# Scheduling of the ACT engine's high-part weight conversion in the two feed-forward up phases

A Trainium2 kernel in raw Bass, reviewed for correctness before it was run.

## The reference

~~~python
import jax, jax.numpy as jnp
from jax import lax
import numpy as np
import math
D_MODEL = 1024
BATCH = 1
SEQ = 512
DEPTH = 1
N_META = 16
FOURIER_GROUPS = 4
FOURIER_GROUP_DIM = 128
FOURIER_WIDTH = FOURIER_GROUPS * FOURIER_GROUP_DIM
CONV_HEADS = 8
CONV_HEAD_DIM = 64
CONV_WIDTH = CONV_HEADS * CONV_HEAD_DIM
CONV_TAPS = 3
N_BRANCHES = 2
D_FF = 2816
RMS_EPS = 1e-6
IN_COLS = FOURIER_WIDTH + 3 * CONV_WIDTH + N_BRANCHES * D_MODEL
def rmsnorm(x, g):
    xf = x.astype(jnp.float32)
    var = jnp.mean(xf * xf, axis=-1, keepdims=True)
    return (xf * lax.rsqrt(var + RMS_EPS) * g.astype(jnp.float32)).astype(x.dtype)
def centred_dwconv(x, w, b):
    half = CONV_TAPS // 2
    L = x.shape[1]
    xp = jnp.pad(x, ((0, 0), (half, half), (0, 0)))
    y = b
    for k in range(CONV_TAPS):
        y = y + xp[:, k:k + L] * w[k]
    return y
def fourier_mix(u):
    bn, L, _ = u.shape
    ug = u.astype(jnp.float32).reshape(bn, L, FOURIER_GROUPS, FOURIER_GROUP_DIM)
    f = jnp.fft.fft2(ug, axes=(1, 3), norm="ortho").real
    return f.reshape(bn, L, FOURIER_WIDTH).astype(u.dtype)
def first_inputs(seed: int = 0) -> dict:
    key = jax.random.key(seed)
    ks = jax.random.split(key, 20)
    f32 = jnp.float32
    def normal(k, shape, fan_in):
        return jax.random.normal(k, shape, f32) * (fan_in ** -0.5)
    def gain(k, shape):
        return 1.0 + 0.02 * jax.random.normal(k, shape, f32)
    def bias(k, shape):
        return 0.01 * jax.random.normal(k, shape, f32)
    return {
        "x": jax.random.normal(ks[0], (BATCH, SEQ, D_MODEL), f32),
        "meta_tokens": jax.random.normal(ks[1], (N_META, D_MODEL), f32),
        "g_mix_pre": gain(ks[2], (DEPTH, D_MODEL)),
        "w_in": normal(ks[3], (DEPTH, D_MODEL, IN_COLS), D_MODEL),
        "b_gates": bias(ks[4], (DEPTH, N_BRANCHES * D_MODEL)),
        "w_fourier": normal(ks[5], (DEPTH, FOURIER_WIDTH, D_MODEL), FOURIER_WIDTH),
        "conv_w_mix": normal(ks[6], (DEPTH, CONV_TAPS, CONV_WIDTH), CONV_TAPS),
        "conv_b_mix": bias(ks[7], (DEPTH, CONV_WIDTH)),
        "w_conv_out": normal(ks[8], (DEPTH, CONV_WIDTH, D_MODEL), CONV_WIDTH),
        "w_out": normal(ks[9], (DEPTH, D_MODEL, D_MODEL), D_MODEL),
        "g_mix_post": gain(ks[10], (DEPTH, D_MODEL)),
        "g_ffn_pre": gain(ks[11], (DEPTH, D_MODEL)),
        "w_up": normal(ks[12], (DEPTH, D_MODEL, 2 * D_FF), D_MODEL),
        "conv_w_ffn": normal(ks[13], (DEPTH, CONV_TAPS, 2 * D_FF), CONV_TAPS),
        "conv_b_ffn": bias(ks[14], (DEPTH, 2 * D_FF)),
        "w_down": normal(ks[15], (DEPTH, D_FF, D_MODEL), D_FF),
        "g_ffn_post": gain(ks[16], (DEPTH, D_MODEL)),
    }
def first_block(x, meta_tokens, g_mix_pre, w_in, b_gates, w_fourier, conv_w_mix, conv_b_mix,
              w_conv_out, w_out, g_mix_post, g_ffn_pre, w_up, conv_w_ffn, conv_b_ffn,
              w_down, g_ffn_post):
    bn = x.shape[0]
    meta = jnp.broadcast_to(meta_tokens[None].astype(x.dtype), (bn, N_META, D_MODEL))
    h_res = jnp.concatenate([meta, x], axis=1)
    L = h_res.shape[1]
    splits = [FOURIER_WIDTH,
              FOURIER_WIDTH + CONV_WIDTH,
              FOURIER_WIDTH + 2 * CONV_WIDTH,
              FOURIER_WIDTH + 3 * CONV_WIDTH]
    for l in range(DEPTH):
        h = rmsnorm(h_res, g_mix_pre[l])
        proj = h @ w_in[l]
        u_a, c_g, b_g, v_b, gate_logits = jnp.split(proj, splits, axis=-1)
        y_a = fourier_mix(u_a) @ w_fourier[l]
        conv_in = c_g * v_b
        y_b = (b_g * centred_dwconv(conv_in, conv_w_mix[l], conv_b_mix[l])) @ w_conv_out[l]
        gates = jax.nn.sigmoid((gate_logits + b_gates[l]).reshape(bn, L, N_BRANCHES, D_MODEL))
        merged = gates[:, :, 0] * y_a + gates[:, :, 1] * y_b
        mix_out = merged @ w_out[l]
        h_res = h_res + rmsnorm(mix_out, g_mix_post[l])
        h2 = rmsnorm(h_res, g_ffn_pre[l])
        up = centred_dwconv(h2 @ w_up[l], conv_w_ffn[l], conv_b_ffn[l])
        a, v = jnp.split(up, 2, axis=-1)
        ffn_out = (jax.nn.gelu(a) * v) @ w_down[l]
        h_res = h_res + rmsnorm(ffn_out, g_ffn_post[l])
    return h_res[:, N_META:]
DILATED_PATTERNS = ((128, 1), (512, 4), (2048, 16))
N_GROUPS = len(DILATED_PATTERNS)
HEADS_PER_GROUP = 4
N_HEADS_A = N_GROUPS * HEADS_PER_GROUP
HEAD_DIM = 128
QKV_WIDTH = N_HEADS_A * HEAD_DIM
ATTN_OUT = HEADS_PER_GROUP * HEAD_DIM
CONV_DIM = D_MODEL
CONV_WIDTH_2 = 31
FFN_CONV_WIDTH = 3
N_BUCKETS = 32
MAX_DISTANCE = 2048
IN_WIDTH = 3 * QKV_WIDTH + 2 * CONV_DIM + 2 * D_MODEL
LN_EPS = 1e-5
NEG_INF = -1e30
def rms_norm(x, g):
    xf = x.astype(jnp.float32)
    y = xf * lax.rsqrt(jnp.mean(xf * xf, axis=-1, keepdims=True) + RMS_EPS)
    return (y * g.astype(jnp.float32)).astype(x.dtype)
def layer_norm(x, g, b):
    xf = x.astype(jnp.float32)
    mu = jnp.mean(xf, axis=-1, keepdims=True)
    xc = xf - mu
    var = jnp.mean(xc * xc, axis=-1, keepdims=True)
    y = xc * lax.rsqrt(var + LN_EPS) * g.astype(jnp.float32) + b.astype(jnp.float32)
    return y.astype(x.dtype)
def causal_depthwise_conv(x, w, b):
    K, C = w.shape
    y = lax.conv_general_dilated(
        x, w[:, None, :].astype(x.dtype), window_strides=(1,), padding=[(K - 1, 0)],
        dimension_numbers=("NWC", "WIO", "NWC"), feature_group_count=C)
    return y + b.astype(x.dtype)
def t5_bucket(dist):
    max_exact = N_BUCKETS // 2
    is_small = dist < max_exact
    d = jnp.maximum(dist, 1).astype(jnp.float32)
    large = max_exact + (jnp.log(d / max_exact) / math.log(MAX_DISTANCE / max_exact)
                         * (N_BUCKETS - max_exact)).astype(jnp.int32)
    large = jnp.minimum(large, N_BUCKETS - 1)
    return jnp.where(is_small, dist, large)
def dilated_group_attention(q, k, v, bias_g, window, dilation):
    B, S, H, Dh = q.shape
    r = dilation
    span = window // dilation
    L = S // r
    nb = -(-L // span)
    Lp = nb * span
    def split(t):
        t = t.reshape(B, L, r, H, Dh).transpose(0, 2, 1, 3, 4)
        t = jnp.pad(t, ((0, 0), (0, 0), (0, Lp - L), (0, 0), (0, 0)))
        return t.reshape(B, r, nb, span, H, Dh)
    def band(t):
        prev = jnp.pad(t, ((0, 0), (0, 0), (1, 0), (0, 0), (0, 0), (0, 0)))[:, :, :-1]
        return jnp.concatenate([prev, t], axis=3)
    qb = split(q)
    kk = band(split(k))
    vv = band(split(v))
    s = jnp.einsum("brnqhd,brnkhd->brnhqk", qb, kk).astype(jnp.float32) * (Dh ** -0.5)
    qi = jnp.arange(span)[:, None]
    ki = jnp.arange(2 * span)[None, :]
    rel = qi + span - ki
    blk = jnp.arange(nb)[:, None, None]
    valid = (rel >= 0) & (rel <= span) & (blk * span + ki - span >= 0)
    bucket = t5_bucket(jnp.maximum(rel, 0) * r)
    bias = bias_g[bucket].astype(jnp.float32).transpose(2, 0, 1)
    s = jnp.where(valid[None, None, :, None], s + bias, NEG_INF)
    m = jnp.max(s, axis=-1)
    p = jnp.exp(s - m[..., None])
    l = jnp.sum(p, axis=-1)
    o = jnp.einsum("brnhqk,brnkhd->brnqhd", p, vv.astype(jnp.float32))
    m = jnp.swapaxes(m, -1, -2)
    l = jnp.swapaxes(l, -1, -2)
    o = o / l[..., None]
    def merge(t):
        t = t.reshape((B, r, Lp) + t.shape[4:])[:, :, :L]
        return jnp.swapaxes(t, 1, 2).reshape((B, S) + t.shape[3:])
    return merge(o), merge(m), merge(l)
def dilated_attention(q, k, v, rel_bias):
    outs, maxes, dens = [], [], []
    for g, (window, dilation) in enumerate(DILATED_PATTERNS):
        hs = slice(g * HEADS_PER_GROUP, (g + 1) * HEADS_PER_GROUP)
        o, m, l = dilated_group_attention(q[:, :, hs], k[:, :, hs], v[:, :, hs],
                                          rel_bias[:, hs], window, dilation)
        outs.append(o); maxes.append(m); dens.append(l)
    o = jnp.stack(outs)
    m = jnp.stack(maxes)
    l = jnp.stack(dens)
    w = l * jnp.exp(m - jnp.max(m, axis=0, keepdims=True))
    return jnp.sum(w[..., None] * o, axis=0) / jnp.sum(w, axis=0)[..., None]
def second_inputs(seed: int = 0) -> dict:
    key = jax.random.key(seed)
    ks = jax.random.split(key, 24)
    f32 = jnp.float32
    nrm = lambda k, shape, scale: jax.random.normal(k, shape, f32) * scale
    gain = lambda k, shape: 1.0 + 0.05 * jax.random.normal(k, shape, f32)
    return {
        "x": jax.random.normal(ks[0], (BATCH, SEQ, D_MODEL), f32),
        "w_in": nrm(ks[1], (DEPTH, D_MODEL, IN_WIDTH), D_MODEL ** -0.5),
        "b_gate": nrm(ks[2], (DEPTH, 2 * D_MODEL), 0.02),
        "rel_bias": nrm(ks[3], (N_BUCKETS, N_HEADS_A), 0.5),
        "w_attn_out": nrm(ks[4], (DEPTH, ATTN_OUT, D_MODEL), ATTN_OUT ** -0.5),
        "conv_dw_w": nrm(ks[5], (DEPTH, CONV_WIDTH_2, CONV_DIM), CONV_WIDTH_2 ** -0.5),
        "conv_dw_b": nrm(ks[6], (DEPTH, CONV_DIM), 0.02),
        "conv_ln_g": gain(ks[7], (DEPTH, CONV_DIM)),
        "conv_ln_b": nrm(ks[8], (DEPTH, CONV_DIM), 0.02),
        "conv_pw_w": nrm(ks[9], (DEPTH, CONV_DIM, D_MODEL), CONV_DIM ** -0.5),
        "w_out": nrm(ks[10], (DEPTH, D_MODEL, D_MODEL), D_MODEL ** -0.5),
        "norm_mix_pre": gain(ks[11], (DEPTH, D_MODEL)),
        "norm_mix_post": gain(ks[12], (DEPTH, D_MODEL)),
        "norm_ffn_pre": gain(ks[13], (DEPTH, D_MODEL)),
        "norm_ffn_post": gain(ks[14], (DEPTH, D_MODEL)),
        "w_up": nrm(ks[15], (DEPTH, D_MODEL, 2 * D_FF), D_MODEL ** -0.5),
        "ffn_conv_w": nrm(ks[16], (DEPTH, FFN_CONV_WIDTH, 2 * D_FF), FFN_CONV_WIDTH ** -0.5),
        "ffn_conv_b": nrm(ks[17], (DEPTH, 2 * D_FF), 0.02),
        "w_down": nrm(ks[18], (DEPTH, D_FF, D_MODEL), D_FF ** -0.5),
    }
def second_block(x, w_in, b_gate, rel_bias, w_attn_out, conv_dw_w, conv_dw_b, conv_ln_g,
              conv_ln_b, conv_pw_w, w_out, norm_mix_pre, norm_mix_post, norm_ffn_pre,
              norm_ffn_post, w_up, ffn_conv_w, ffn_conv_b, w_down):
    B, S, D = x.shape
    for layer in range(DEPTH):
        h = rms_norm(x, norm_mix_pre[layer])
        proj = h @ w_in[layer].astype(h.dtype)
        q, k, v, glu_in, gates = jnp.split(
            proj, np.cumsum([QKV_WIDTH, QKV_WIDTH, QKV_WIDTH, 2 * CONV_DIM]).tolist(), axis=-1)
        q = q.reshape(B, S, N_HEADS_A, HEAD_DIM)
        k = k.reshape(B, S, N_HEADS_A, HEAD_DIM)
        v = v.reshape(B, S, N_HEADS_A, HEAD_DIM)
        a = dilated_attention(q, k, v, rel_bias).reshape(B, S, ATTN_OUT).astype(x.dtype)
        y_a = a @ w_attn_out[layer].astype(x.dtype)
        c_val, c_gate = jnp.split(glu_in, 2, axis=-1)
        c = c_val * jax.nn.sigmoid(c_gate)
        c = causal_depthwise_conv(c, conv_dw_w[layer], conv_dw_b[layer])
        c = jax.nn.silu(layer_norm(c, conv_ln_g[layer], conv_ln_b[layer]))
        y_c = c @ conv_pw_w[layer].astype(x.dtype)
        g = jax.nn.sigmoid(gates + b_gate[layer].astype(gates.dtype))
        g_a, g_c = jnp.split(g, 2, axis=-1)
        mixed = g_a * y_a + g_c * y_c
        out = mixed @ w_out[layer].astype(x.dtype)
        x = x + rms_norm(out, norm_mix_post[layer])
        h = rms_norm(x, norm_ffn_pre[layer])
        u = h @ w_up[layer].astype(h.dtype)
        u = causal_depthwise_conv(u, ffn_conv_w[layer], ffn_conv_b[layer])
        u_gate, u_val = jnp.split(u, 2, axis=-1)
        f = jax.nn.gelu(u_gate, approximate=True) * u_val
        y = f @ w_down[layer].astype(f.dtype)
        x = x + rms_norm(y, norm_ffn_post[layer])
    return x
def setup_inputs(seed=0):
    out = dict(first_inputs(seed))
    for name, value in second_inputs(seed + 1).items():
        if name != "x":
            out[name + "_2"] = value
    return out
def reference(
    x, meta_tokens, g_mix_pre, w_in, b_gates, w_fourier, conv_w_mix, conv_b_mix, w_conv_out,
    w_out, g_mix_post, g_ffn_pre, w_up, conv_w_ffn, conv_b_ffn, w_down, g_ffn_post, w_in_2,
    b_gate_2, rel_bias_2, w_attn_out_2, conv_dw_w_2, conv_dw_b_2, conv_ln_g_2, conv_ln_b_2,
    conv_pw_w_2, w_out_2, norm_mix_pre_2, norm_mix_post_2, norm_ffn_pre_2, norm_ffn_post_2,
    w_up_2, ffn_conv_w_2, ffn_conv_b_2, w_down_2,
):
    x = first_block(
        x, meta_tokens, g_mix_pre, w_in, b_gates, w_fourier, conv_w_mix, conv_b_mix, w_conv_out,
        w_out, g_mix_post, g_ffn_pre, w_up, conv_w_ffn, conv_b_ffn, w_down, g_ffn_post,
    )
    return second_block(
        x, w_in_2, b_gate_2, rel_bias_2, w_attn_out_2, conv_dw_w_2, conv_dw_b_2, conv_ln_g_2,
        conv_ln_b_2, conv_pw_w_2, w_out_2, norm_mix_pre_2, norm_mix_post_2, norm_ffn_pre_2,
        norm_ffn_post_2, w_up_2, ffn_conv_w_2, ffn_conv_b_2, w_down_2,
    )
_drawn_inputs = setup_inputs
def setup_inputs(seed=0):
    import zlib
    import numpy as np
    out = dict(_drawn_inputs(seed))
    spreads = {}
    factors = {'b_gates': 8.0,
     'conv_b_mix': 7.19,
     'g_mix_post': 3.018,
     'g_ffn_pre': 2.872,
     'conv_b_ffn': 5.981,
     'g_ffn_post': 14.79,
     'b_gate_2': 38.48,
     'conv_ln_b_2': 55.926,
     'ffn_conv_b_2': 23.197,
     'rel_bias_2': 3.258,
     'conv_dw_b_2': 31.187,
     'conv_ln_g_2': 23.206,
     'norm_mix_pre_2': 4.672,
     'norm_mix_post_2': 17.342,
     'norm_ffn_pre_2': 4.257,
     'norm_ffn_post_2': 19.8}
    for name, (base, spread) in spreads.items():
        noise = np.random.default_rng([zlib.crc32(name.encode()), seed]).standard_normal(out[name].shape)
        drawn = base * np.exp(spread * noise) if base else spread * noise
        out[name] = __import__('jax').numpy.asarray(drawn.astype(out[name].dtype))
    for name, factor in factors.items():
        out[name] = (out[name] * factor).astype(out[name].dtype)
    return out
~~~

## The kernel before

This version passed the check below.

Parts that the change does not touch are left out, as marked.

~~~python
from contextlib import ExitStack
import numpy as np
import concourse.bass as bass
from concourse import mybir
P = 128
D = 1024
KD = D // P
SEQ = 512
N_META = 16
L1 = N_META + SEQ
CUT = 12
N1 = L1 - CUT
H1 = N1 // 2
FW = 512
KF = FW // P
D_FF = 2816
KFF = D_FF // P
HALF1 = L1 // 2
ROWS = 89
RT = 3
HEADS = 4
GROUPS = ((128, 1), (512, 4), (2048, 16))
NG = len(GROUPS)
QB = SEQ // P
TAPS = 31
BUCKETS = 32
MAX_DISTANCE = 2048
RMS_EPS = 1e-6
LN_EPS = 1e-5
NEG_INF = -1e30
SCALE = float(P) ** -0.5
PIECE = KD * P
PHASES = (
# ... lines 34 to 43 left out
CHUNKS = _c
VECS = (("g_mix_pre", 8), ("b_gates", 16), ("conv_w_mix", 12), ("conv_b_mix", 4), ("g_mix_post", 8),
# ... lines 46 to 49 left out
VCOL = {}
# ... lines 51 to 54 left out
NV = _n
READY = {}
# ... lines 57 to 61 left out
SQ = {}
# ... lines 63 to 66 left out
SQP = {name: KD * n for n, name in enumerate(("pre1", "pre1f", "pre2", "pre2f"))}
CUT_AT = {"pre1": 0, "pre1f": 8, "pre2": 24, "pre2f": 40}
UPDATE_AT = {"post1": 0, "post1f": 16, "post2": 32}
HALF_TILES = {"post1": (4, 5, 6, 7), "post1f": (6, 7), "post2": (4, 5, 6, 7)}
HALF_AT = {"post1": 0, "post1f": 4, "post2": 6}
REMOVED_AFTER = {4: {-1: 0, 1: 1, 3: 2, 5: 3}, 2: {-1: 0, 5: 1}}
ADDED_AFTER = {4: {-1: 0, 2: 1, 3: 2, 5: 3}, 2: {-1: 0, 5: 1}}
NORMS = {"pre1": (L1 // 6, 6), "post1": (N1 // 6, 3), "pre1f": (N1 // 6, 6), "post1f": (P, 2), "pre2": (P, QB),
         "ln": (P, QB), "post2": (P, 2), "pre2f": (P, QB)}
NTH = {}
for _name in NORMS:
    for _h in (0, 1) if _name.startswith("post") else (None,):
        NTH[_name, _h] = len(NTH) + 1
SPREAD = {}
for _name, _h in NTH:
    if _h != 0:
        SPREAD[_name, _h] = len(SPREAD) + 1
SLOTS = 9 * HEADS + 16
V_FROM = (0, 10, 26)
QK_FROM = (4, 14, 20, 30)
GATES_FROM = 36
ATT_AT = (10, 20, 30, 40)
R = 4
TILE_BANK = [n % 4 if n < GATES_FROM else (2, 3, 0)[n % 3] for n in range(SLOTS)]
FREE_AT = [max([m + 1 for m in range(n) if TILE_BANK[m] == TILE_BANK[n]], default=n - 3) for n in range(SLOTS)]
LR = SEQ // R
NAT_AT = (3 * 256, 0, 256, 512)
RES_AT = 3 * 256 + P
PROBS_W = RES_AT + R * 256
TURNS = (((0, 0), (0, 1)), ((0, 2), (0, 3)), ((1, 0), (1, 1)), ((1, 2), (1, 3)))
def head_at(n, offset):
    return ATT_AT.index(n - offset) if n - offset in ATT_AT else None
def in_slot(n):
    for kind, starts, count in (("v", V_FROM, QB), ("qk", QK_FROM, 2 * NG)):
        for i, first in enumerate(starts):
            if first <= n < first + count:
                return kind, i, n - first
    return "gate", 0, n - GATES_FROM
TAPS_A_GLU = (2, 3)
TAPS_FROM = 3
TAPS_TO = [(KD - TAPS_FROM) * sum(TAPS_A_GLU)]
for _s in range(SLOTS):
    _taps = 4 if head_at(_s, 0) is not None or head_at(_s, 1) is not None else \
        5 if head_at(_s, 2) is not None or head_at(_s, 4) is not None or head_at(_s, 5) is not None or _s in (19, 29) else \
        7 if _s in (37, 38) else 6
    TAPS_TO.append(min(TAPS_TO[-1] + _taps, TAPS * KD))
CONV_AT = {min(n for n in range(SLOTS) if TAPS_TO[n] >= TAPS * (m + 1)): m for m in range(KD)}
assert list(CONV_AT.values()) == list(range(KD))
MEAN_AT = 43
SQUARED_AT = {MEAN_AT - 1: (0, 1), MEAN_AT: (2, 3, 4), MEAN_AT + 1: (5, 6, 7)}
CENTRED_AT = {MEAN_AT - 1: (0, 1, 2, 3, 4), MEAN_AT: (5, 6, 7)}
LN_AT = MEAN_AT + 5
assert LN_AT + 4 <= SLOTS
MEAN_BANK = 1
TURNED_AT = (5, 8)
TOGETHER = KFF - 3
BIAS_W = 384
STAT = 4
SUMS_AT = 496
SLOTS_W = 4
PAIRS_OF = {"u": (0, 3, 1, 0), "up1": (3, 0, 1, 3, 0, 1, 2, 3, 0, 1, 2, 3),
            "glu": (0, 1, 2, 3, 5, 6, 7, 4), "up2": (0, 1, 2, 3, 5, 6, 7, 4, 0, 1, 2, 3)}
KEPT = {"up1": 2, "glu": 3, "up2": 5}
LO_AHEAD = {1: 6, 2: 7, 3: 8, 4: 9, 6: 10, 7: 11, 8: 12, 9: 13, 10: 14, 11: 15, 13: 16, 14: 17, 15: 18}
HI_AHEAD = {1: (7, 8), 2: (9, 10), 3: (11, 12), 4: (13,), 5: (14,)}
OUT_BANKS = {"out1": ((0, 1, 6, 7), (2, 3, 0, 1)), "out2": ((6, 7, 0, 1), (2, 3, 6, 7))}
BY_ACT = {"u": 3, "up1": 3, "glu": 0, "up2": 0}
FRONT_AT = {0: (0, 0), 1: (0, 1), 2: (1, 0), 3: (1, 1), 4: (2, None)}
FRONT_UNITS = ((0, (0, 1, 2)), (1, (0, 1, 2)), (0, (3,)), (1, (3,)), (0, (4,)), (1, (4,)), (2, (0, 1, 2, 3, 4)),
               (0, (5,)), (1, (5,)), (2, (5,)), (0, (6, 7)), (1, (6, 7)), (2, (6, 7)))
WARM = 9
def bucket_of(d):
    exact = BUCKETS // 2
    if d < exact:
        return d
    b = exact + int(np.float32(np.log(np.float32(d / exact))) / np.float32(np.log(MAX_DISTANCE / exact))
                    * np.float32(BUCKETS - exact))
    return min(b, BUCKETS - 1)
def bucket_runs(g):
    window, dilation = GROUPS[g]
    by = max(dilation // R, 1)
    runs = []
    for y in range(BIAS_W):
        d = 255 - y if g == 0 else R * (P - 1 - y)
        if d < 0 or d > window or d % dilation:
            continue
        b = bucket_of(d)
        if runs and runs[-1][0] == b:
            runs[-1][2] = y + 1
        else:
            runs.append([b, y, y + 1, by])
    return runs
def two_block_kernel(nc, x_in, w_in, vec_in, dftc_in, dftp_in, rel_in, gain_in, out):
    F32, F32R = mybir.dt.float32, mybir.dt.float32r
    ALU = mybir.AluOpType
    ACT = mybir.ActivationFunctionType
    AX = mybir.AxisListType
    ds = bass.ds
    with ExitStack() as ctx:
        def sem(name):
            return ctx.enter_context(nc.semaphore(name))
        at = [(nc.sbuf_base + 511) // 512 * 512]
        def put(name, shape, dt=F32, offset=None):
            size = int(np.prod(shape[1:])) * 4
            if offset is None:
                offset = at[0]
                at[0] += (size + 31) // 32 * 32
            assert offset + size <= nc.sbuf_usable_end, (name, offset + size)
            return nc.alloc_sbuf_tensor_at(name, list(shape), dt, offset=offset)
        raw_at = at[0]
# ... lines 177 to 268 left out
        ps = ctx.enter_context(nc.psum_tensor("ps", [P, 8, 512], F32))
        bias_dram = nc.dram_tensor("bias_rows_dram", [NG * HEADS, BIAS_W], F32, kind="Internal").ap()
        stats_dram = nc.dram_tensor("stats_dram", [2, SEQ, 2], F32, kind="Internal").ap()
        bias_copies = nc.dram_tensor("bias_copies_dram", [NG * HEADS, P, BIAS_W], F32, kind="Internal").ap()
# ... lines 273 to 346 left out
        def vec(name, n):
            return vecs[:, VCOL[name] + n:VCOL[name] + n + 1] if isinstance(n, int) else vecs[:, ds(n + VCOL[name], 1)]
        def halves(t):
            return t.rearrange("p (h n) -> p h n", h=2)
        def tile_psum(pair, two):
            return ps[:, 2 * pair:2 * pair + 2, 0:H1] if two else ps[:, pair, :]
        def stat(name, h=None):
            w, blocks = NORMS[name]
            if h is not None:
                return ps[:, STAT + h, 0:w * blocks]
            return ps[:, stat_bank(name), :] if blocks == QB else ps[:, STAT:STAT + 2, 0:w * blocks // 2]
# ... lines 358 to 365 left out
        def turn_blocks(t):
            out, at_ = [], 0
            for kind, i in TURNS[t]:
# ... lines 369 to 373 left out
                for n, (g, kb, src) in enumerate(pairs):
                    out.append((kind, i, g, kb, src, at_, n == 0, n == len(pairs) - 1))
                    at_ += P
            return out
# ... lines 378 to 408 left out
        def _(pool):
# ... lines 410 to 427 left out
            for g in range(NG):
                for bucket, y0, y1, by in bucket_runs(g):
                    n = len(range(y0, y1, by))
                    pool.tensor_copy(bias_rows[:, g, y0:y1:by], rel[:, g, bucket:bucket + 1].broadcast_to([HEADS, n])) \
                        .then_inc(bias_filled, 1)
            pool.wait_ge(bias_filled, sum(len(bucket_runs(g)) for g in range(NG)))
            for g in range(NG):
                pool.dma_start(bias_dram[g * HEADS:(g + 1) * HEADS, :], bias_rows[:, g, :]).then_inc(bias_stored, 16)
# ... lines 436 to 466 left out
        def _(pe):
            def three_passes(pair, slot, w_at, k, operand, spans, start, stop):
                hi_part, lo_part = operand
                cols = slice(w_at * P, (w_at + 1) * P)
                for n, (w, xx) in enumerate(((whi, hi_part), (whi, lo_part), (wlo, hi_part))):
                    for h, (a, b) in enumerate(spans):
                        bank = 2 * pair + h if len(spans) == 2 else pair
                        last = pe.matmul(ps[:, bank, 0:b - a], w[:, slot, cols], xx[:, k, a:b],
                                         start=start and n == 0, stop=stop and n == 2)
# ... lines 476 to 484 left out
            def product(pair, slot, w_at, kts, k0, operand, spans, start, stop, middle=None):
                for k in range(kts):
                    if middle is not None and k == kts // 2:
                        middle()
                    last = three_passes(pair, slot, w_at + k, k0 + k, operand, spans, start and k == 0,
                                        stop and k == kts - 1)
                return last
            def one_piece_tile(phase, n, s, pair, read, operand, spans, middle=None):
                pe.wait_ge(w_split, n + (C0[phase] + 1))
                pe.wait_ge(tile_read, read + T0[phase])
                product(pair, s, 0, KD, 0, operand, spans, True, True, middle).then_inc(w_used, 1)
            def warm_up():
                pe.wait_ge(set_up, 1)
                for n in range(WARM):
                    pe.matmul(ps[:, STAT + 1, 0:P], ones[:, :], ones[:, :], start=True, stop=True)
            def front_unit(p, k, spans):
                cols = slice(k * P, (k + 1) * P)
                def both(w, xx, start, stop):
                    for h, (a, b) in enumerate(spans):
                        last = pe.matmul(ps[:, 2 * PAIRS_OF["u"][p] + h, 0:b - a], w[:, p, cols], xx[:, k, a:b],
                                         start=start, stop=stop)
                    return last
# ... lines 507 to 510 left out
                if p == 0:
                    pe.wait_ge(x_hi, k + 1)
                both(whi, xh, k == 0, False)
                if p == 0:
                    pe.wait_ge(operand_ready, k + 1)
                both(whi, xl, False, False)
                if k == 0 and p < 2:
                    pe.wait_ge(front_lo, p + 1)
                elif k == 0 or k == KD // 2 and p < 2:
                    pe.wait_ge(w_split, p + 1)
                return both(wlo, xh, False, k == KD - 1)
            def front_tiles(spans):
                for p, ks in FRONT_UNITS:
# ... lines 524 to 548 left out
            def norm_tiles_by_halves(phase, operand, spans, ready, post, pre, row):
# ... lines 550 to 553 left out
                pe.wait_ge(w_split, C0[phase] + 1)
                pe.wait_ge(half_read, HALF_AT[post] + len(HALF_TILES[post]))
                for k in range(KD // 2):
                    pe.wait_ge(operand_ready, ready + k + 1)
# ... lines 558 to 587 left out
                for n in range(3, len(pairs)):
# ... lines 589 to 593 left out
                    if n == 3:
                        sum_channels(pre)
            def start_tiles(phase, operand, spans, ready, ahead, rotate, first=0):
                for p, ks in ((0, range(KD - 1)), (1, range(ahead)), (0, range(KD - 1, KD)), (1, range(ahead, KD))):
                    if not ks:
# ... lines 599 to 616 left out
            def out_tiles(phase, post, operand, row, spans, ready):
# ... lines 618 to 621 left out
                free = {(0, 0): (tile_read, T0[phase] + (3 if phase == "out1" else 2)), (0, 2): (tile_read, T0[phase] + 3), (1, 0): (tile_read, T0[phase] + 4),
                        (1, 2): (half_read, HALF_AT[post] + 1), (1, 3): (half_read, HALF_AT[post] + 2)}
                halved_tiles(phase, post, [(n, KD, 0, n - 4, True, True) for n in range(4, 8)], operand, spans,
                             OUT_BANKS[phase], free)
            def down_tiles(dn, post, f_name):
# ... lines 627 to 639 left out
                for c in range(2):
                    pe.wait_ge(w_split, C0[dn] + 18 + c + 1)
                    for k in range(KD):
                        for h in range(2):
                            last = half_passes(banks[h][0], 0, (18 + c) % 4, k, KD * c + k, (fh, fl), half2[h],
                                               c == 0 and k == 0, False)
                    last.then_inc(w_used, 1)
                steps = [(20, 6, 2 * KD, 0, False, True), (21, KD, 0, 1, True, False), (22, KD, KD, 1, False, False),
                         (23, 6, 2 * KD, 1, False, True)]
                halved_tiles(dn, post, steps, (fh, fl), half2, banks, {})
            def down_by_tokens():
# ... lines 651 to 686 left out
            def tiles_after_norm(phase, tiles, operand, spans, points=()):
                rotate = 4
                ends = (len(PAIRS_OF[phase]) // 4,) + points + (tiles // 4,)
                for n, (first, end) in enumerate(zip(ends, ends[1:])):
                    if n:
# ... lines 692 to 695 left out
            def sum_channels(name, h=None):
# ... lines 697 to 702 left out
                else:
                    pe.wait_ge(sq_used, 2 + SQ[name] + KD + len(HALF_TILES[name]) * h)
                if h == 0:
                    last = pe.matmul(ps[:, STAT, 0:w * blocks], ones[:, :], acc[:, 0:w * blocks], start=True, stop=True)
                else:
                    for b in range(blocks):
                        at_ = SUMS_AT + b
                        last = pe.matmul(ps[0:w, bank, at_:at_ + 1], acc[:, (first + b) * w:(first + b + 1) * w],
                                         ones[:, 0:1], start=True, stop=True)
                last.then_inc(sums_ready, 1)
            def spread_inverse(name, h=None):
                w, blocks = NORMS[name]
                pe.wait_ge(inv_ready, SPREAD[name, h])
                for b in range(blocks):
                    bank, at_ = (STAT + h, b * w) if h is not None else \
                        (stat_bank(name), b * w) if blocks == QB else (STAT + b // 3, b % 3 * w)
                    last = pe.matmul(ps[:, bank, at_:at_ + w], roots[0:w, 1, b:b + 1].broadcast_to([w, P]),
                                     ident[0:w, 0:w], start=True, stop=True)
                last.then_inc(spread_ready, 1)
            def half_piece_tiles(phase, piece, slot, tile, pair, operand, spans):
                pe.wait_ge(w_split, piece + (C0[phase] + 1))
                for a in range(2):
                    pe.wait_ge(tile_read, tile + (T0[phase] + a - 3))
                    last = product(pair + a, slot, 4 * a, 4, 0, operand, spans, True, True)
                last.then_inc(w_used, 1)
            def ffn(up, dn, operand, row, halves_, h_name, f_name, before, norm, after):
                norm_tiles_by_halves(up, operand, halves_, READY[h_name] - 2 * KD, before, norm, row)
                tiles_after_norm(up, 2 * KFF, operand, row, TURNED_AT if up == "up2" else ())
                if dn == "down1":
                    down_tiles(dn, after, f_name)
# ... lines 733 to 741 left out
            def channel_dft(p):
# ... lines 743 to 745 left out
                for r in range(RT):
                    for h in range(2):
                        even, odd = (folded[:, part, 2 * p + h, r * ROWS:(r + 1) * ROWS] for part in range(2))
                        both = ps[0:ROWS, STAT + r, 0:2 * P].rearrange("p (q h c) -> p h q c", q=2, h=2)[:, h]
                        pe.matmul(both, even, dftc[:, 0:P].rearrange("p (q c) -> p q c", q=2), start=True, stop=True)
                        c0 = 2 * P + half * h
                        last = pe.matmul(ps[0:ROWS, STAT + r, c0:c0 + half], odd, dftc[:, P:P + half],
                                         start=True, stop=True)
                last.then_inc(dft_rows, 1)
            def row_dft(p):
# ... lines 756 to 812 left out
            def nat_scores(j):
# ... lines 814 to 816 left out
                for i in range(QB):
                    k0, k1 = nat_keys(i)
                    bank, at_ = 4 + NAT_AT[i] // SEQ, NAT_AT[i] % SEQ
                    last = pe.matmul(ps[:, bank, at_:at_ + k1 - k0], qk[j % 2][:, 0, i * P:(i + 1) * P],
                                     qk[j % 2][:, NG, k0:k1], start=True, stop=True)
                last.then_inc(scores_ready, 1)
            def res_scores(j):
                if j:
                    pe.wait_ge(operand_ready, READY["h2"] + j)
                for r in range(R):
                    for g in (1, 2):
                        at_ = 256 * (r % 2) + P * (g - 1)
                        last = pe.matmul(ps[:, 6 + r // 2, at_:at_ + P], qk[j % 2][:, g, r * LR:(r + 1) * LR],
                                         qk[j % 2][:, NG + g, r * LR:(r + 1) * LR], start=True, stop=True)
                last.then_inc(scores_ready, 1)
            def turn_probs(j, t):
# ... lines 833 to 850 left out
            def mid_tile(n):
                if head_at(n, 7) is not None:
                    turn_probs(head_at(n, 7), 0)
                    turn_probs(head_at(n, 7), 1)
                if head_at(n, 8) is not None:
                    weigh_values(head_at(n, 8), 0)
                    weigh_values(head_at(n, 8), 1)
                    turn_probs(head_at(n, 8), 2)
                    turn_probs(head_at(n, 8), 3)
                if head_at(n, 9) is not None:
                    weigh_values(head_at(n, 9), 2)
                    weigh_values(head_at(n, 9), 3)
# ... lines 863 to 866 left out
            for n in range(SLOTS):
                if head_at(n, 1) is not None:
                    nat_scores(head_at(n, 1))
                    res_scores(head_at(n, 1))
                if n == MEAN_AT:
                    pe.wait_ge(mean_sum, 1)
                    pe.matmul(ps[:, MEAN_BANK, :], ones[:, :], acc[:, 0:SEQ], start=True, stop=True) \
                      .then_inc(mean_ready, 1)
                kind, i, at = in_slot(n)
# ... lines 876 to 891 left out
        def _(act):
# ... lines 893 to 917 left out
            def unscaled(phase, n, width):
                piece_used(phase, n)
                dst = ut[:, n, :] if phase == "u" else stage[:, n, 0:width] if n < 2 else tmp[:, n - 2, 0:width]
                pair = PAIRS_OF[phase][n]
                act.activation(halves(dst), ps[:, 2 * pair:2 * pair + 2, 0:width // 2], ACT.Identity) \
                   .then_inc(tile_read, 1)
# ... lines 924 to 934 left out
            def after_squares(name, phase, func):
                root(name)
                if func is not None:
                    act.preload_act_table(func)
                w_to_hi(phase, 0, 4 if phase == "u" else 5)
# ... lines 940 to 961 left out
            def half_tile(post, t, h, bank, dst, gain):
                tiles = HALF_TILES[post]
                i = tiles.index(t)
                n = SQ[post] + tiles[0] + len(tiles) * h + i
                w, blocks = NORMS[post]
                if h == 0:
                    act.wait_ge(half_done, HALF_AT[post] + i + 1)
                square(n, ps[:, bank, 0:w * blocks], sq[:, n % 2, 0:w * blocks])
                act.activation(dst[:, t, h * w * blocks:(h + 1) * w * blocks], ps[:, bank, 0:w * blocks], ACT.Identity,
                               scale=vec(gain, t)).then_inc(tile_read if h else half_read, 1)
            def cut_by_halves(post, pre, phase, func, gain, a, second_half, dst):
                w = NORMS[post][0] * NORMS[post][1]
                after = REMOVED_AFTER[len(HALF_TILES[post])]
                root(post, 0)
                for h in range(2):
                    for k in range(-1, KD):
                        if k >= 0:
                            if k == 0 and h == 0 and pre == "pre2":
                                act.wait_ge(w_used, C0["down1"] + 22)
                            act.wait_ge(res_ready, UPDATE_AT[post] + KD * h + k + 1)
                            act.activation(dst(k)[:, h * w:(h + 1) * w], res[:, k, a + h * w:a + (h + 1) * w],
                                           ACT.Identity, scale=vec(gain, k)).then_inc(x_hi, 1)
                        if h == 0 and k in after:
                            second_half(after[k])
                        if h == 0 and k in (2, 3, 5):
                            w_to_hi(phase, 0, (k - 1) // 2)
                    if h == 0:
                        root(post, 1)
                        w_to_hi(phase, 0, 3)
                squares_of_res(pre, phase, a, a + 2 * w)
                after_squares(pre, phase, func)
            def staged(phase, n, slot, src, dst, func=ACT.Identity):
                act.wait_ge(stage_free, n + (G0[phase] + 1))
                act.activation(dst, src, func).then_inc(tile_read, 1)
            def keep_turned(n):
                for t in range(2 * n, 2 * n + 2):
                    for h in range(2):
                        act.wait_ge(turned, 2 * t + h + 1)
                        act.activation(token_rows(t, h), ps[:, 4 + 2 * (t % 2) + h, :].rearrange("p (k c) -> p k c", c=P),
                                       ACT.Copy).then_inc(turned_kept, 1)
            def down_by_tokens():
                for n in range(3, KFF):
                    w_to_hi("down2", 0, n)
                for t in range(QB):
                    for h in range(2):
                        act.wait_ge(block_done, 2 * t + h + 1)
                        act.activation(squared[:, 2 * t + h, :], ps[:, 2 * t + h, :], ACT.Square,
                                       accum_out=token_sums[:, t, h:h + 1]).then_inc(block_summed, 1)
                    act.wait_ge(token_total_ready, t + 1)
                    act.activation(token_root[:, t:t + 1], token_total[:, t:t + 1], ACT.Sqrt, bias=small[:, 2:3],
                                   scale=1.0 / D).then_inc(token_root_ready, 1)
            def ffn(up, dn):
                unrolled = len(PAIRS_OF[up]) // 4
                def up_body(it):
                    for s in range(4):
                        if not isinstance(it, int):
                            w_to_hi(up, it, s + 3)
                        elif s % 2:
                            for n in HI_AHEAD.get(it * 2 + s // 2, ()):
                                w_to_hi(up, 0, n)
                        if s % 2:
                            act.wait_ge(a_ready, it * 2 + (s // 2 + 1 + KFF * (up == "up2")))
                            act.activation(work[:, 1, 0:SEQ], work[:, 0, 0:SEQ], ACT.Gelu_apprx_tanh) \
                               .then_inc(gelu_ready, 1)
                for it in range(unrolled):
                    up_body(it)
                ends = (unrolled,) + (TURNED_AT if up == "up2" else ()) + (KFF // 2,)
                for n, (first, end) in enumerate(zip(ends, ends[1:])):
                    if n:
                        keep_turned(n - 1)
                    with act.Fori(first, end) as it:
                        up_body(it)
                act.preload_act_table(ACT.Sqrt)
                if dn == "down2":
                    down_by_tokens()
                    return
                act.wait_ge(tile_read, T0[dn])
                post = "post1f"
                gain = "g_ffn_post"
                for m in range(6):
                    for c in range(3):
                        n = 3 * m + c
                        if c == 2:
                            piece_used(dn, n)
                            square(SQ[post] + m, tile_psum(m % 4, False), sq[:, m % 2, 0:SEQ])
                            act.activation(down[:, m, :], tile_psum(m % 4, False), ACT.Identity, scale=vec(gain, m)) \
                               .then_inc(tile_read, 1)
                        w_to_hi(dn, 0, n + 3)
                w_to_hi(dn, 0, 21)
                w_to_hi(dn, 0, 22)
                half_tile(post, 6, 0, 2, down, gain)
                w_to_hi(dn, 0, 23)
                half_tile(post, 7, 0, 6, down, gain)
            def second_down_half(dn, i):
                piece_used(dn, (20, 23)[i])
                half_tile("post1f", 6 + i, 1, (3, 7)[i], down, "g_ffn_post")
            def out_tile(phase, post, n, mix, gain):
                piece_used(phase, n)
                if phase == "out1":
                    pair = (n + 2) % 4
                    square(SQ[post] + n, tile_psum(pair, True), halves(sq[:, n % 2, 0:N1]))
                    act.activation(halves(mix[:, n, :]), tile_psum(pair, True), ACT.Identity, scale=vec(gain, n)) \
                       .then_inc(tile_read, 1)
                else:
                    square(SQ[post] + n, tile_psum(n % 4, False), sq[:, n % 2, 0:SEQ])
                    act.activation(mix[:, n, :], tile_psum(n % 4, False), ACT.Identity, scale=vec(gain, n)) \
                       .then_inc(tile_read, 1)
                w_to_hi(phase, 0, n + 3)
            def out_halves(phase, post, mix, gain):
                for n in range(4):
                    out_tile(phase, post, n, mix, gain)
# ... lines 1073 to 1108 left out
            with act.Fori(0, 2) as it:
                for s in range(4):
                    piece_used("branches1", it * 4 + s)
                    for a in range(2):
                        staged("branches1", it * 8 + (2 * s + a), a, tile_psum(2 - 2 * (s % 2) + a, True),
                               halves(stage[:, a, 0:N1]))
                    w_to_hi("branches1", it, s + 3)
# ... lines 1116 to 1157 left out
            def turned_probs(j, t):
                width = P * len(turn_blocks(t))
                act.wait_ge(probs_turned, 4 * j + t + 1)
                if 4 * j + t >= 2:
# ... lines 1162 to 1173 left out
            for n in range(SLOTS):
# ... lines 1175 to 1186 left out
                elif kind == "qk" and at % NG:
                    act.activation(qk[i % 2][:, at, :].rearrange("p (r l) -> p r l", r=R),
                                   tile_psum(TILE_BANK[n], False).rearrange("p (l r) -> p r l", r=R), ACT.Identity) \
                       .then_inc(tile_read, 1)
                elif kind == "qk":
                    act.activation(qk[i % 2][:, at, :], tile_psum(TILE_BANK[n], False), ACT.Identity) \
                       .then_inc(tile_read, 1)
                else:
                    act.activation(gates2[:, at, :], tile_psum(TILE_BANK[n], False), ACT.Sigmoid,
                                   bias=vec("b_gate_2", at)) \
                       .then_inc(tile_read, 1)
# ... lines 1198 to 1202 left out
                if n in CONV_AT:
                    conv_out(CONV_AT[n])
                if head_at(n, 9) is not None:
                    attention_hi(head_at(n, 9))
                if head_at(n, 0) is not None:
                    exps(head_at(n, 0), 0)
                if head_at(n, 1) is not None and head_at(n, 1) < HEADS - 1:
                    exps(head_at(n, 1), 1)
                if n == ATT_AT[-1] + 2:
                    exps(HEADS - 1, 1)
                if head_at(n, 4) is not None:
                    exp_shares(head_at(n, 4))
                if head_at(n, 5) is not None:
                    normalised(head_at(n, 5), 0)
                if head_at(n, 6) is not None:
                    normalised(head_at(n, 6), 1)
                for late in range(2):
                    if head_at(n, 6 + late) is not None:
                        turned_probs(head_at(n, 6 + late), 2 * late)
                        turned_probs(head_at(n, 6 + late), 2 * late + 1)
# ... lines 1223 to 1232 left out
            for n in range(4):
                piece_used("attnout", n)
                for a in range(2):
                    staged("attnout", 2 * n + a, a, tile_psum(2 * (n % 2) + a, False), stage[:, a, 2:2 + SEQ])
                w_to_hi("attnout", 0, n + 3)
            for n in range(KD):
                piece_used("pw", n)
                staged("pw", n, n % 2, tile_psum(n % 4, False), stage[:, n % 2, 2:2 + SEQ])
                w_to_hi("pw", 0, n + 3)
            act.preload_act_table(ACT.Sqrt)
# ... lines 1243 to 1248 left out
        def _(dve):
# ... lines 1250 to 1275 left out
            def add_half(post, i, h):
                tiles = HALF_TILES[post]
                n = SQ[post] + tiles[0] + len(tiles) * h + i
                w = NORMS[post][0] * NORMS[post][1]
                dve.wait_ge(sq_ready, n + 1)
# ... lines 1281 to 1328 left out
            def update_by_halves(post, pre, phase, src, a, gain, hi_part, lo_part):
                w = NORMS[post][0] * NORMS[post][1]
                after = ADDED_AFTER[len(HALF_TILES[post])]
                def lower(k, h):
                    c0, c1 = h * w, (h + 1) * w
# ... lines 1334 to 1357 left out
            def scaled(phase, n, slot, dst):
                dve.wait_ge(w_used, n + (C0[phase] + 1))
                dve.tensor_tensor(dst, tile_psum(slot, False), rstd[:, 0:SEQ], ALU.mult).then_inc(tile_read, 1)
            def scaled1(phase, n, slot, dst, by):
                dve.wait_ge(w_used, n + (C0[phase] + 1))
                dve.tensor_tensor(halves(dst), tile_psum(slot, True), halves(by), ALU.mult).then_inc(tile_read, 1)
            def two_taps_more(dst, src, at_, width, w, tile, tiles, last):
                step(dve.scalar_tensor_tensor(out=dst, in0=src(at_, width), scalar=vec(w, tile), in1=dst,
# ... lines 1366 to 1369 left out
            def down_by_tokens():
# ... lines 1371 to 1376 left out
                for t in range(QB):
# ... lines 1378 to 1386 left out
                    for h in range(2):
                        rows = token_rows(t, h)
                        dve.scalar_tensor_tensor(
                            out=rows, in0=gained[:, t % 2, h * SEQ:(h + 1) * SEQ].rearrange("p (k c) -> p k c", c=P),
                            scalar=token_inv[:, t:t + 1], in1=rows, op0=ALU.mult, op1=ALU.add).then_inc(out_ready, 1)
            def ffn(up, dn, off, w, b, name, f_name):
                def for_gelu(instruction):
                    instruction.then_inc(a_ready, 1)
                def two_pairs(it):
                    it_n = 4 * it if isinstance(it, int) else KFF
                    for h in range(2):
                        dve.wait_ge(operand_ready, it * 2 + (READY[f_name] - KFF + h))
                        for s in range(2):
                            n = 2 * h + s
                            if up == "up1" and it_n + n < BY_ACT[up]:
                                dve.wait_ge(tile_read, T0[up] + n + 1)
                                src = (tmp if h else stage)[:, s, 0:N1]
                                step(dve.tensor_tensor(stage[:, s, 0:N1], src, rstd[:, 0:N1], ALU.mult))
                                after_step()
                            elif up == "up1":
                                pair = PAIRS_OF[up][it_n + n] if it_n + n < len(PAIRS_OF[up]) else n
                                scaled1(up, it * 4 + n, pair, stage[:, s, 0:N1], rstd[:, 0:N1])
                            else:
                                bank = PAIRS_OF[up][it_n + n] if it_n + n < len(PAIRS_OF[up]) else n
                                scaled(up, it * 4 + n, bank, stage[:, s, 2:2 + SEQ])
                            if not isinstance(it, int):
                                w_to_lo(up, it, n + 3)
                            elif it_n + n in LO_AHEAD:
                                w_to_lo(up, 0, LO_AHEAD[it_n + n])
                            dve.wait_ge(tile_read, it * 4 + (T0[up] + n + 1))
                            row = work[:, 2 * s, 0:SEQ]
                            m = it * 2 + h
# ... lines 1419 to 1422 left out
                            two_taps_more(row, lambda a, n: stage[:, s, a:a + n], off, SEQ, w, m + s * KFF, 2 * KFF,
                                          for_gelu if s == 0 else step)
                        dve.wait_ge(gelu_ready, it * 2 + (h + 1 + KFF * (up == "up2")))
                        after_step()
                        step(dve.tensor_tensor(work[:, 3, 0:SEQ], work[:, 1, 0:SEQ], work[:, 2, 0:SEQ], ALU.mult))
# ... lines 1428 to 1432 left out
                        dve.tensor_tensor(f_lo, work[:, 3, 0:SEQ], f_hi.bitcast(F32), ALU.subtract) \
                           .then_inc(operand_ready, 1)
                dve.wait_ge(rstd_ready, 2 if up == "up1" else 5)
                first = len(PAIRS_OF[up]) // 4 + 1
                for it in range(first):
# ... lines 1438 to 1712 left out
            for n in range(SLOTS):
                t = TAPS_TO[n]
                if head_at(n, 5) is not None:
# ... lines 1716 to 1719 left out
                    share_factors(head_at(n, 5))
                waits = any(head_at(n, off) is not None for off in (0, 1, 9))
                before_lo = TAPS_TO[n + 1] if waits else (TAPS_TO[n] + TAPS_TO[n + 1]) // 2
                for tt in range(t, before_lo):
# ... lines 1724 to 1827 left out
def kernel(**inputs):
# ... lines 1829 to 1853 left out
    args = [nc.dram_tensor(name, v.shape, mybir.dt.from_np(v.dtype), kind="ExternalInput").ap()
            for name, v in arrays.items()]
    out = nc.dram_tensor("out_dram", (QB, P, D), mybir.dt.float32, kind="ExternalOutput").ap()
# ... lines 1857 to 1860 left out
~~~

## The change

The first trips of the up phases already convert weight pieces on ACT through the `HI_AHEAD` table, ahead of the tiles that consume them. This version unrolls one more trip on ACT, so the table covers trips 0 to 3 and reaches piece 18, matching the range of `LO_AHEAD` and the four unrolled trips on DVE. Piece 15 is now rounded before the sixth gelu instead of after it, which lets DVE's low part of that piece start sooner. The remaining trips keep the regular `s + 3` schedule inside `Fori`.

~~~diff
--- before.py
+++ after.py
@@ -127,9 +127,9 @@
 PAIRS_OF = {"u": (0, 3, 1, 0), "up1": (3, 0, 1, 3, 0, 1, 2, 3, 0, 1, 2, 3),
             "glu": (0, 1, 2, 3, 5, 6, 7, 4), "up2": (0, 1, 2, 3, 5, 6, 7, 4, 0, 1, 2, 3)}
 KEPT = {"up1": 2, "glu": 3, "up2": 5}
 LO_AHEAD = {1: 6, 2: 7, 3: 8, 4: 9, 6: 10, 7: 11, 8: 12, 9: 13, 10: 14, 11: 15, 13: 16, 14: 17, 15: 18}
-HI_AHEAD = {1: (7, 8), 2: (9, 10), 3: (11, 12), 4: (13,), 5: (14,)}
+HI_AHEAD = {1: (7, 8), 2: (9, 10), 3: (11, 12), 4: (13,), 5: (14, 15), 6: (16,), 7: (17, 18)}
 OUT_BANKS = {"out1": ((0, 1, 6, 7), (2, 3, 0, 1)), "out2": ((6, 7, 0, 1), (2, 3, 6, 7))}
 BY_ACT = {"u": 3, "up1": 3, "glu": 0, "up2": 0}
 FRONT_AT = {0: (0, 0), 1: (0, 1), 2: (1, 0), 3: (1, 1), 4: (2, None)}
 FRONT_UNITS = ((0, (0, 1, 2)), (1, (0, 1, 2)), (0, (3,)), (1, (3,)), (0, (4,)), (1, (4,)), (2, (0, 1, 2, 3, 4)),
@@ -1010,12 +1010,12 @@
                     act.wait_ge(token_total_ready, t + 1)
                     act.activation(token_root[:, t:t + 1], token_total[:, t:t + 1], ACT.Sqrt, bias=small[:, 2:3],
                                    scale=1.0 / D).then_inc(token_root_ready, 1)
             def ffn(up, dn):
-                unrolled = len(PAIRS_OF[up]) // 4
-                def up_body(it):
+                unrolled = len(PAIRS_OF[up]) // 4 + 1
+                def up_body(it, ahead=False):
                     for s in range(4):
-                        if not isinstance(it, int):
+                        if not ahead:
                             w_to_hi(up, it, s + 3)
                         elif s % 2:
                             for n in HI_AHEAD.get(it * 2 + s // 2, ()):
                                 w_to_hi(up, 0, n)
@@ -1023,9 +1023,9 @@
                             act.wait_ge(a_ready, it * 2 + (s // 2 + 1 + KFF * (up == "up2")))
                             act.activation(work[:, 1, 0:SEQ], work[:, 0, 0:SEQ], ACT.Gelu_apprx_tanh) \
                                .then_inc(gelu_ready, 1)
                 for it in range(unrolled):
-                    up_body(it)
+                    up_body(it, True)
                 ends = (unrolled,) + (TURNED_AT if up == "up2" else ()) + (KFF // 2,)
                 for n, (first, end) in enumerate(zip(ends, ends[1:])):
                     if n:
                         keep_turned(n - 1)
~~~

## The check

The check is the build for the chip, then a run in the instruction-level simulator with its race detector on. The run must end, and the outputs must be finite and agree with the reference within bounds. The ways it can end:

A. it passes
B. a data race: two accesses to the same memory (SBUF, PSUM or DRAM) that nothing orders, a PSUM bank conflict among them
C. a semaphore race: a wait that different increments can meet, or an increment or clear that is not ordered with a wait and can change what the wait sees
D. deadlock or hang: instructions wait on each other for ever, whether the build finds the cycle, the simulator stops, or the run times out
E. NaN or inf turns up in an output or on the way
F. wrong values: finite, but they differ from the reference by more than the check allows
G. a read of memory that was never written or still holds another tile's data, or an access out of bounds
H. the build refuses the kernel: no space, an operand or instruction that the hardware rules do not allow, or a check of the builder such as low-precision accumulation
I. the chip stops the program with an error

## The review, before the run

Only ACT's instruction order in `ffn` changes. PE, DVE and the load queues keep their code. The questions are coverage of the pieces, the waits ACT now meets earlier, and the loop bounds. The body of `w_to_hi` is not shown, so its waits are inferred from its callers.

**Coverage of pieces.**
- Both `PAIRS_OF["up1"]` and `PAIRS_OF["up2"]` have 12 entries, so `unrolled` goes from 3 to 4.
- The key is `it * 2 + s // 2` at odd `s`, so trips 0 to 3 visit keys 0 to 7.
- The table gives 7,8 / 9,10 / 11,12 / 13 / 14,15 / 16 / 17,18. That is 7 to 18, each once and in order.
- The loop's first conversion is `w_to_hi(up, 4, 3)`, piece 19. Before, the table ended at 14 and the loop began at 3·4+3 = 15. Neither version has a gap or a repeat.
- Count-based waits on hi pieces therefore see the same sequence.
- The tail is unchanged: trip 10 still converts 43 to 46, which runs into the down phase.

**What moves.** The old trip 3 did 15, 16, gelu 6, 17, 18, gelu 7. The new one does 16, gelu 6, 17, 18, gelu 7. Piece 15 moved from just after gelu 5 to just before it. That is the only reordering.

**Deadlock through piece 15.**
- With four weight slots, piece 15 goes in slot 3 and needs tile 11 finished (`w_used` at 12 relative to `C0`).
- Tile 11 needs `w_split` for piece 11. `HI_AHEAD[3]` and `LO_AHEAD[7]` supply it, both earlier.
- Tile 11 also needs a free bank. In up1, pair 3 was last used by tile 7. In up2, bank 3 was last used by tile 3. DVE reads both before pair 5.
- Even a stricter wait, for tile 10's read, closes: DVE reads tile 10 in pair 5 at `s == 0`, before any wait for gelu 5.
- DVE then runs `w_to_lo` for 14, and ACT issues hi 14 before hi 15. No path leads back to gelu 5.

**Later pieces.**
- Piece 16 needs tile 12, whose lo part came at `LO_AHEAD[8]`.
- Pieces 17 and 18 need tiles 13 and 14, whose lo parts came at keys 9 and 10. These sit in the same places relative to gelu 6 and 7 as before.
- Keys 2 and 3 already ran further ahead: 2m+6 there, against 2m+5 at m = 5 and 2m+4 at 6 and 7.

**Raw weight buffers.** Piece 15's load must wait for an older lo conversion. DVE has reached lo 13 before it waits for gelu 4, so even a short raw ring cannot block.

**Overwrites of `whi`.** Slot 3 is read by PE for tile 11 and by DVE when it makes lo 11. PE waits for `w_split` before tile 11, so the `w_used` wait orders both reads before the new write.

**Gelu buffers.** ACT writes `work[:, 1, 0:SEQ]` after `a_ready`. DVE increments that after the previous pair's multiply in its own order. The thresholds `it * 2 + (...)` become plain integers at trip 3 with the same values. `gelu_ready` still gets 22 increments per phase.

**Loop bounds.** up1 runs `Fori(4, 11)`. up2 runs 4–5, 5–8 and 8–11, with `keep_turned` still before trips 5 and 8. The first is a one-trip loop, but not empty. DVE already uses `first = len(PAIRS_OF[up]) // 4 + 1`.

**The `ahead` flag.** It replaces `isinstance(it, int)`. Unrolled calls pass True and loop calls leave it False, so the right branch is taken.

**Numerics, shapes, banks.** No operand, dtype, address or PSUM access changes.

Least trust goes to hi 15 in front of gelu 5, because ACT now blocks there on PE. After that comes the hidden code, in case another phase also reads `HI_AHEAD`. The old end at 14 fits these two phases exactly, which makes that unlikely.

A 94%, B 1%, C 1%, D 2%, E 0%, F 1%, G 0.5%, H 0.5%, I 0%.

Forecast: A.

## The result

The version passed the check. It also gave the right result on a Trainium2 chip.

## An earlier try

An earlier version of this change deadlocked:

~~~text
DeadlockException: Deadlock detected!
simulate(): machine quiescent with 8 timeline(s) still parked — deadlock:
  core 0 I-12467: parked on SemWait { wait: SyncWait { sync_type: semaphore, id: 120, ant_name: Some("w_hi"), wait_mode: sem_ge_reg, wait_value: None, wait_reg: Some("DVE_tmp_12464") }, receive_overhead_ns: 7 }
  core 0 I-12469: parked on DeviceAcquire { device: Engine { engine: DVE, component: WAIT_STAGE }, role: OTHER, parts: DeviceParts { mask: 65535, mode: 0 } }
  core 0 I-12782: parked on SemWait { wait: SyncWait { sync_type: semaphore, id: 96, ant_name: Some("barrier_Pool_Activation_PE_DVE_SP_gather"), wait_mode: sem_ge_imm, wait_value: Some(4), wait_reg: None }, receive_overhead_ns: 8 }
  core 0 I-12788: parked on SemWait { wait: SyncWait { sync_type: semaphore, id: 122, ant_name: Some("w_used"), wait_mode: sem_ge_reg, wait_value: None, wait_reg: Some("SP_tmp_141") }, receive_overhead_ns: 0 }
  core 0 I-6910: parked on SemWait { wait: SyncWait { sync_type: semaphore, id: 121, ant_name: Some("w_split"), wait_mode: sem_ge_reg, wait_value: None, wait_reg: Some("PE_tmp_6906") }, receive_overhead_ns: 12 }
[cut]
~~~

From that version to this one:

~~~diff
--- before.py
+++ after.py
@@ -1006,31 +1006,31 @@
                     for h in range(2):
                         act.wait_ge(block_done, 2 * t + h + 1)
                         act.activation(squared[:, 2 * t + h, :], ps[:, 2 * t + h, :], ACT.Square,
                                        accum_out=token_sums[:, t, h:h + 1]).then_inc(block_summed, 1)
                     act.wait_ge(token_total_ready, t + 1)
                     act.activation(token_root[:, t:t + 1], token_total[:, t:t + 1], ACT.Sqrt, bias=small[:, 2:3],
                                    scale=1.0 / D).then_inc(token_root_ready, 1)
             def ffn(up, dn):
                 unrolled = len(PAIRS_OF[up]) // 4 + 1
-                def up_body(it):
+                def up_body(it, ahead=False):
                     for s in range(4):
-                        if not isinstance(it, int):
+                        if not ahead:
                             w_to_hi(up, it, s + 3)
                         elif s % 2:
                             for n in HI_AHEAD.get(it * 2 + s // 2, ()):
                                 w_to_hi(up, 0, n)
                         if s % 2:
                             act.wait_ge(a_ready, it * 2 + (s // 2 + 1 + KFF * (up == "up2")))
                             act.activation(work[:, 1, 0:SEQ], work[:, 0, 0:SEQ], ACT.Gelu_apprx_tanh) \
                                .then_inc(gelu_ready, 1)
                 for it in range(unrolled):
-                    up_body(it)
+                    up_body(it, True)
                 ends = (unrolled,) + (TURNED_AT if up == "up2" else ()) + (KFF // 2,)
                 for n, (first, end) in enumerate(zip(ends, ends[1:])):
                     if n:
                         keep_turned(n - 1)
                     with act.Fori(first, end) as it:
                         up_body(it)
                 act.preload_act_table(ACT.Sqrt)
                 if dn == "down2":
                     down_by_tokens()
~~~

## Which parts matter

Each of these was run through the same check:

- the change without its part at lines 131 to 131 (from `HI_AHEAD = {1: (7, 8), 2: (9, 10), 3: (11, 12), 4: (13,), 5: (14,)}`) of the kernel before: deadlocked ("DeadlockException: Deadlock detected! / simulate(): machine quiescent with 11 timeline(s) still parked — deadlock: /   core 0 I-10456: parked on SemWait { wait: SyncWait { sync_type: semaphore, id: 120, ant_name: Some("w_hi"), wait_mode: sem_ge_imm, wait_value: Some(64), wait_reg: None }, receive_overhead_ns: 7 }")
- the change without its part at lines 1027 to 1027 (from `up_body(it)`) of the kernel before: failed with a data race ("RaceCondition: Single-core race (core 0) / READ(raw_49) without proper synchronization with prior op WRITE(raw_49) that updates w_landed3 to 224, but this READ only waited on w_landed3 >= 208. The prior op is SDMA packets on HWDGE queue of SP (qSPDynamicHW) engines 0,1,2,3,4,5,6,7,8,9,10,11,12,13,14,15 (#66 on engine 0). / Prior Instruction I-178 :  SP DMACopy out=[dt.float32@raw_49_set+3072:[[4096, 128], [1, 1024]], R64[SP_bcreg0_lo:SP_bcreg0_hi]] in=[dt.float32@w_dram_set:R[SP_tmp_176][[1024, 128], [1, 1024]], R64[SP_bcreg0_lo:SP_bcreg0_hi]] queue=qSPD")

## Why

**One-trip loop in up2.** Both phases have 12 entries in `PAIRS_OF`, so `unrolled` is now 4. With `TURNED_AT = (5, 8)`, up2 on ACT runs `Fori(4, 5)`, `Fori(5, 8)` and `Fori(8, 11)`. Before the change the first of these was `Fori(3, 5)`, with two trips.

The earlier try differed from this version only in the test `not isinstance(it, int)` and in the `ahead` parameter with its argument `True`. The unrolled calls take the table branch under either test. The two versions can therefore differ only if some `Fori` handed `up_body` a Python int.

Loops of two or more trips worked with that test in the kernel before. That leaves `Fori(4, 5)`. The body of `Fori` is not printed, so this is an inference, though a narrow one.

With an int 4, the keys are 8 and 9. `HI_AHEAD` has neither, so pieces 19 to 22 (4·4+3 to 4·4+6) are never rounded. The order in code then gives:
- DVE, trip 4, tile 16: `w_to_lo(up, it, n + 3)` is piece 19. It stands before the tap step that increments `a_ready` for pair 8.
- ACT, trip 4: the wait on `a_ready` for pair 8 comes first. The next `w_to_hi` on ACT would be piece 23, in the loop after it.

DVE waits for a piece that ACT has passed over, and ACT waits for DVE. The log fits: DVE is parked on `w_hi` and PE on `w_split`, both through registers. No printed line of the log names ACT's own place.

In the present version `if not ahead:` no longer depends on what kind of index the loop yields, so piece 19 comes before gelu 8.

**Table against unrolled trips.** Keys 0 to 7 yield pieces 7 to 18, and the loop starts at 19. With the old table kept, pieces 15 to 18 are missing. DVE reaches lo 15 at tile 11 (`11: 15`), after `a_ready` for pair 5. ACT can finish gelu 5 and then stops at `a_ready` for pair 6, while its next conversion lies after gelu 7.

That run deadlocked on `w_hi` with immediate value 64. If `C0["up1"]` is 48 (32 + 8 + 8 pieces by the weight shapes; `PHASES` is not printed), 64 is piece 15 plus one.

**The `True` argument.** Without it the unrolled trips run `w_to_hi(up, it, s + 3)` and start again at piece 3. Yet the table starts at 7, so pieces up to 6 must already have been rounded.

That run failed with a race on `raw_49`: the read waited for `w_landed3 >= 208`, while the prior write raises it to 224. With 48 earlier pieces and four raw slots (the code for the ring is not printed, but the message shows rows of 4096 elements, loads of 1024 and the offset 3072), up1 piece 3 is the thirteenth load of slot 3, and 13·16 = 208. Piece 7 is the fourteenth, 224. The numbers fit a second reading of piece 3 while piece 7 replaces it. The message does not name the reading engine.

**Piece 15 before gelu 5.** This is the only real reordering. Its slot was last used by tile 11, whose lo part comes at tile 7. DVE's path to `a_ready` for pair 5 needs lo 14 but not hi 15, and ACT issues 14 first. The passing run agrees with this.

**Not settled.** The body of `w_to_hi` is not shown, and no timing is given. A table that keeps 15 after gelu 5 with four unrolled trips was not run. Neither was a fifth unrolled trip, which would make the first up2 loop empty.

## On a chip

This version also gave the right result on a Trainium2 chip, so for this run the main question is closed; nothing shown says whether the move saves time there. The simulator's race detector does look at whether a weight load has landed: in the run without `True` it refused a read of `raw_49` that had waited for too small a count of `w_landed3`. The Trainium skill, "DMA: Bandwidth & Descriptors", says that a count shared by two DMAs in flight can be met early; the name `w_landed3` suggests one semaphore per raw slot, and the load code that would settle it here is left out.

## The review in hindsight

The forecast was right. What carried it was the count "each once and in order" for pieces 7 to 18 with 19 next, together with "the right branch is taken" for the flag. The runs show that both parts are needed: keeping the old table deadlocks and dropping `True` races.

There is a gap in the reasoning, though each step named here was right for this version. "The first is a one-trip loop, but not empty" asked only whether the loop runs, not what kind of index it hands over. The flag was then treated as a plain replacement for `isinstance(it, int)`. The two facts belong together: raising `unrolled` turned `Fori(3, 5)` into `Fori(4, 5)`, and, if that loop hands over an int as inferred above, the flag is what keeps pieces 19 to 22 from being skipped there. The earlier try suggests that this was the fragile spot, while "Least trust goes to hi 15 in front of gelu 5" pointed at an ordering that held.

The review also did not say what the opposite slip would do, namely convert pieces 3 to 6 a second time from raw slots that may already be in the course of being refilled.

## What to carry to other kernels

When a change unrolls more trips, work out the trip count of every remaining loop and look for one that has become a single trip. Where a remaining loop may have a single trip, do not choose a schedule by testing the Python type of the loop index; pass the choice explicitly. Then list the work items of the unrolled part and of the loop side by side: in the runs above a missing item ended in deadlock, and falling back to the loop schedule in the unrolled trips, which by the code repeats items already done, ended in a data race on a buffer being refilled.
